# A change to a kernel

A Trainium2 kernel in raw Bass. Each change is traced through the code before it is run; then its result is given, and at the end why.

## The inputs

From the reference program:

~~~python
D_MODEL = 1024
BATCH = 1
SEQ = 1024
DEPTH = 2
DEC_BATCH = 8
DEC_SEQ = 16
PAST_LEN = 1024
CHUNK = 64
Q_BLOCK = 128
N_EVEN = (DEPTH + 1) // 2
N_ODD = DEPTH // 2
DN_ALPHA = (2.0 * DEPTH) ** 0.25
DN_BETA = (8.0 * DEPTH) ** -0.25
LN_EPS = 1e-5
NORM_EPS = 1e-6
ROPE_THETA = 500000.0
MLA_HEADS = 8
MLA_Q_LORA = 256
MLA_KV_LORA = 256
MLA_NOPE = 64
MLA_ROPE = 32
MLA_V = 64
MLA_SCALE = (MLA_NOPE + MLA_ROPE) ** -0.5
RET_HEADS = 8
RET_DK = 64
RET_DV = 64
RET_THETA = 10000.0
GLA_HEADS = 4
GLA_DK = 64
GLA_DV = 128
GLA_LOW_RANK = 16
GLA_GATE_NORM = 16.0
SWA_HEADS = 8
SWA_KV_HEADS = 2
SWA_GROUP = SWA_HEADS // SWA_KV_HEADS
SWA_HD = 64
WINDOW = 128
WINDOW_CHUNKS = WINDOW // CHUNK
SWA_ROT = SWA_HD // 4
SWA_SCALE = SWA_HD ** -0.5
D_FF = 2816
CONV_W = 3
EVEN_SIZES = (MLA_Q_LORA, MLA_KV_LORA, MLA_ROPE, RET_HEADS * RET_DK, RET_HEADS * RET_DK, RET_HEADS * RET_DV, RET_HEADS * RET_DV)
IN_EVEN = sum(EVEN_SIZES)
IN_ODD = sum(ODD_SIZES)
~~~

The reference program's inputs, by name, type and shape:

~~~text
x_prompt: float32 [1, 1024, 1024]
x_sample: float32 [8, 16, 1024]
cache_mla_ckv: float32 [1, 8, 1024, 256]
cache_mla_kpe: float32 [1, 8, 1024, 32]
state_ret: float32 [1, 8, 8, 64, 64]
state_gla: float32 [1, 8, 4, 64, 128]
cache_swa_k: float32 [1, 8, 128, 2, 64]
cache_swa_v: float32 [1, 8, 128, 2, 64]
state_ffn_conv: float32 [2, 8, 2, 5632]
w_in_even: float32 [1, 1024, 2592]
mla_q_norm: float32 [1, 256]
mla_w_uq: float32 [1, 256, 768]
mla_kv_norm: float32 [1, 256]
mla_w_ukv: float32 [1, 256, 1024]
ret_norm: float32 [1, 512]
w_out_even: float32 [1, 1024, 1024]
w_in_odd: float32 [1, 1024, 2320]
gla_w_a2: float32 [1, 16, 256]
gla_b_a: float32 [1, 256]
gla_norm: float32 [1, 512]
swa_sinks: float32 [1, 8]
w_out_odd: float32 [1, 1024, 1024]
ffn_w_up: float32 [2, 1024, 5632]
ffn_conv_w: float32 [2, 3, 5632]
ffn_conv_b: float32 [2, 5632]
ffn_w_down: float32 [2, 2816, 1024]
ln_mix_g: float32 [2, 1024]
ln_mix_b: float32 [2, 1024]
ln_ffn_g: float32 [2, 1024]
ln_ffn_b: float32 [2, 1024]
~~~

## The kernel

This version passes the check below. Parts that the changes do not touch are left out, as marked.

~~~python
from contextlib import contextmanager
import numpy as np
import concourse.bass as bass
from concourse import mybir
F = mybir.dt.float32
R = mybir.dt.float32r
ACT = mybir.ActivationFunctionType
ALU = mybir.AluOpType
AX = mybir.AxisListType
P = 128
D = 1024
KD = D // P
# ... lines 13 to 90 left out
    def wait(self, pe, k, i=0):
# ... lines 92 to 104 left out
def phase_latents(c, M):
# ... lines 106 to 113 left out
    names = ("hi", "w_hi", "x_lo", "w_lo_pool", "w_lo_dve", "projected", "evacuated", "transposed", "latT_ready", "kpe_projected", "kpe_ready",
             "squares", "rstd", "normed", "consts", "stored", "dve", "act", "new_kept")
    (xh, wh, xlo, wlp, wlv, prj, ev, tr, tev, kp, kr, rs_in, rs_out, nd, ld, outs, dch, ach, kept) = (c.sem("lat_" + n) for n in names)
# ... lines 117 to 134 left out
    with nc.Block() as block:
        @block.sync
        def _(sp):
# ... lines 138 to 145 left out
            sp.wait_ge(nd, NT)
# ... lines 147 to 158 left out
        def _(pe):
# ... lines 160 to 167 left out
            def transposes(t):
                pe.wait_ge(nd, t + 1)
# ... lines 170 to 249 left out
        def _(dve):
# ... lines 251 to 263 left out
            def norm(n):
                dve.wait_ge(rs_out, n + 1)
                for t in range(HALVES[n].start, HALVES[n].stop):
# ... lines 267 to 270 left out
                    last.then_inc(nd, 1)
# ... lines 272 to 287 left out
            dve.wait_ge(nd, NT)
            nc.vector.tensor_copy(M.ckv_s[:], lat[:, TP, 256:512]).then_inc(kept, 1)
def phase_mla_prompt(c, M):
# ... lines 291 to 305 left out
    ORDER = (0, 3, 1, 4, 2, 5, 6, 7)
# ... lines 307 to 774 left out
        self.POOL, self.DVE = (0, 1, 2, 4, 5), (3, 6, 7)
# ... lines 776 to 795 left out
def phase_linear(c, block, ret, X, G):
# ... lines 797 to 826 left out
    S = c.sb(tag + "_state", [DK, 3, P])
# ... lines 828 to 836 left out
    names = ("consts", "chunk_used", "qk_ready", "vg_ready", "transposed", "qkT_ready", "scored", "pT_ready", "kv_done", "state_ready",
             "pv_done", "o_ready", "stats", "rstd", "turn_done", "vm_ready", "s0_loaded", "stored", "s1_ready", "dve", "act", "zeroed", "s0_used", "sc_ready", "s1_stored")
# ... lines 839 to 846 left out
    if True:
# ... lines 848 to 1057 left out
        def _(dve):
# ... lines 1059 to 1127 left out
            def centre(i, tiles):
                dve.wait_ge(orr, 9 * i + tiles[-1] + 1)
                if i + 1 < TURNS:
                    dve.wait_ge(pv, 9 * i + 9)
                    dve.sem_inc(s0u, 1)
                o = outputs_of(i, tiles).rearrange("p t (h d) -> p t h d", h=HH)
                if ret:
                    link(nc.vector.tensor_reduce(out=heads(tiles), in_=o, axis=AX.X, op=ALU.add))
                    link(nc.vector.tensor_scalar(heads(tiles), heads(tiles), -1.0 / dv, None, ALU.mult))
                    link(nc.vector.tensor_tensor(o, o, stats_of(tiles), ALU.add))
# ... lines 1138 to 1151 left out
            def norm_late(part):
                if part == 0:
                    centre(TURNS - 1, LATE)
# ... lines 1155 to 1164 left out
            for s in range(TILES + 2):
# ... lines 1166 to 1182 left out
                if s >= NT + 3:
                    i, p = (s - 3) // NT - 1, (s - 3) % NT
                    if p == 0:
                        centre(i, range(NT))
# ... lines 1187 to 1190 left out
                if s == TILES - 3:
                    centre(TURNS - 1, EARLY)
# ... lines 1193 to 1196 left out
def phase_swa(c, G, N):
# ... lines 1198 to 1230 left out
    ORDER = (TP,) + tuple(range(TP))
# ... lines 1232 to 1681 left out
class Norm:
    def __init__(self, c, tag, gain, bias, order=tuple(range(NT))):
# ... lines 1684 to 1689 left out
        names = ("eps", "stats", "std", "rstd", "normed", "scaled", "x_ready")
        self.ep, self.var, self.std, self.rs, self.nd, self.gd, self.xr = (c.sem(tag + s) for s in names)
# ... lines 1692 to 1695 left out
    def stats(self, dve, link, n):
        x, nc = self.row(n), self.nc
        for q in range(2):
            last = nc.vector.bn_stats(self.sts[:, q, :], x[:, q * 512:(q + 1) * 512])
        link(last)
        link(nc.vector.bn_aggr(self.mv[:, n % 2, :], self.sts[:].rearrange("p a b -> p (a b)")))
        dve.sem_inc(self.var, 1)
# ... lines 1703 to 1711 left out
    def rstd(self, dve, link, n):
        nc, mv = self.nc, self.mv
        dve.wait_ge(self.std, n + 1)
        link(nc.vector.reciprocal(mv[:, n % 2, 1:2], mv[:, n % 2, 1:2]))
        link(nc.vector.tensor_scalar(self.nb[:, n % 2:n % 2 + 1], mv[:, n % 2, 0:1], mv[:, n % 2, 1:2], -1.0, ALU.mult, ALU.mult))
        dve.sem_inc(self.rs, 1)
    def centre(self, dve, link, n, gain):
        x = self.row(n)
        link(self.nc.vector.scalar_tensor_tensor(x, x, self.mv[:, n % 2, 0:1], gain, ALU.subtract, ALU.mult))
    def finish(self, dve, link, n, bias, done):
        mv = self.mv[:, n % 2, 1:2]
        dve.wait_ge(self.std, n + 1)
        link(self.nc.vector.reciprocal(mv, mv))
        for b in range(2):
            x = self.row(n)[:, b * 512:(b + 1) * 512]
            last = self.nc.vector.scalar_tensor_tensor(x, x, mv, bias[b], ALU.mult, ALU.add)
        last.then_inc(done, 1)
    def normalise(self, act, n):
        act.wait_ge(self.rs, n + 1)
        x = self.row(n)
        self.nc.scalar.activation(x, x, ACT.Identity, bias=self.nb[:, n % 2:n % 2 + 1], scale=self.mv[:, n % 2, 1:2]).then_inc(self.nd, 1)
    def scale(self, pool, n):
        pool.wait_ge(self.nd, n + 1)
# ... lines 1735 to 1740 left out
def phase_trunk(c, block, layer, m, L, N):
# ... lines 1742 to 1782 left out
    ORDER = (TP, 0, 1, 2, 3, 4, 5, 6, 7)
# ... lines 1784 to 1790 left out
    def g_at(i, x):
        return (0 if x == 4 else P + x * P) if i in (M5, M3) else x * P
    def d_operand(g, i, k):
        return d12[g][k][:] if i in (M5, M6) else draw(k, {M2: 2, M3: 3, M1: 0, M7: 3, M4: 2}[i])
    def draw_row(k, odd):
        if k in draw_at:
            return draw_at[k][:, 2 * odd:2 * odd + 2, :]
        at = (0, 1, None, 2, 3)[k]
        return draw_xT[:, 4 * (at % 2) + 2 * odd:4 * (at % 2) + 2 * odd + 2, 576 * (at // 2):576 * (at // 2) + 512]
    mnorm = Norm(c, tag + "m_", mgb[:, 0, :], mgb[:, 1, :])
    fnorm = Norm(c, tag + "f_", fg[:], fb[:], ORDER)
    resid = A["x_in"] if layer == 0 else A["x1"]
    dst = A["x1"] if layer == 0 else A["o_y"]
    flat = lambda a, b: PS[:, a:b, :].rearrange("p b n -> p (b n)")
    names = ("gb_loaded", "x_used", "mix_transposed", "mixT_hi", "mixT_ready", "last_half", "projected",
             "x_transposed", "xT_hi", "xT_ready", "dve")
    (gl_, xu, mt, mh, ml, lh, om, xt, xh, xlo, dch) = (c.sem(tag + s) for s in names)
    xl = [c.sem(f"{tag}x_loaded{s}") for s in range(2)]
    xk = [c.sem(f"{tag}x_kept{t}") for t in range(0, NT, 2)]
    names = ("consts", "a_loaded", "b_loaded", "up_hi", "up_split", "up_done", "u_taken",
             "xT_kept", "t_ready", "t_hi", "t_lo", "w_sums", "w_hi", "w_lo", "product", "act_taken", "u11_taken", "dve_taken",
             "c0_ready", "conv_done", "halo_ready", "state_kept", "silu_done", "gated", "g_copied", "g_ready", "conv_link", "g_link",
             "s3_stored", "s24_stored", "odd_stored", "even_stored")
    (cl, la, lb, uh, us, um, ur, xf, tq, th, tl, sd, wh, wl, pr, ea, e11, ev,
     c0, cvd, hl, sk, si, gd, gc, gr, cch, gch, st3, st24, sto, ste) = (c.sem(tag + s) for s in names)
    names = ("g_hi", "g_lo", "d_sums", "d_hi", "d_lo", "b12_hi", "b12_lo", "rest_used", "step_done", "down_done", "added",
             "stored", "y_stored", "odd_normed", "norm_rows_in_psum")
    (ah, al, ts, bh, bl, b2h, b2l, ra, ds, dm, ad, outs, ys, fodd, rp) = (c.sem(tag + s) for s in names)
    if more:
        fxt, fxh, fxlo = (c.sem(tag + s) for s in ("fx_transposed", "fxT_hi", "fxT_ready"))
    gld = [c.sem(f"{tag}g{n}_loaded") for n in range(6)]
    dld = [c.sem(f"{tag}d{n}_loaded") for n in range(6)]
    rld = [c.sem(f"{tag}rest{n}_loaded") for n in range(2)]
    lab = (la, lb)
    LAST = NJ - 1
    STD = 2
    LOOP = NJ - STD - 2
    ORDER0 = ((1, 0), (1, 1), (0, 0), (0, 1), (1, 2), (1, 3), (0, 2), (0, 3))
    ORDER1 = tuple((ab, g) for ab in (1, 0) for g in range(4))
    BANK0 = (0, 1, 0, 1, 2, 3, 2, 3)
    BANK1 = (0, 1, 2, 3, 0, 1, 2, 3)
    END = 14 * (LAST - STD)
    M2, M5, M3, M1, M6, M7, M4 = range(7)
    WITH_SAMPLE = (M2, M5, M3, M1)
    ONTO = (M3, M6, M7, M4)
    STEPS = [(g, i, k) for g in range(2) for i in range(7) for k in range(len(GROUPS[g]))]
    AT_STEP = {x: n for n, x in enumerate(STEPS)}
    LAST_PRODUCT = AT_STEP[1, M4, 0]
    ends_product = lambda n: STEPS[n][2] == len(GROUPS[STEPS[n][0]]) - 1
    inner_steps = lambda n: len([x for x in range(n + 1) if not ends_product(x)])
    SUMS_IN = lambda g, i: {M3: (M6,), M1: (M7, M4) if g else (M7,), M6: () if g else (M4,)}.get(i, ())
    SUMS = [(g, x, k) for g in range(2) for i in range(7) for k in range(len(GROUPS[g])) for x in ((M5,) if i == M2 else SUMS_IN(g, i))]
    SUMMED_BY = {x: n + 1 for n, x in enumerate(SUMS)}
    tiles_of = lambda i: 5 if i in WITH_SAMPLE else 4
    PIECES = [(g, i, x) for g in range(2) for i in range(7) for x in range(tiles_of(i))]
    DONE = {x: n + 1 for n, x in enumerate(PIECES)}
    TAKEN = {x: n + 1 for n, x in enumerate(x for x in PIECES if x[1:] != (M5, 4))}
    FIRST_REST = AT_STEP[1, M2, 0]
    REST_STEPS = {FIRST_REST + x: n for n, x in enumerate((1, 2, 5, 6, 10, 11, 15, 16, 20))}
    def after(n):
        g, i, k = STEPS[n]
        return AT_STEP.get((g, i + 1, k) if i < M4 else (g + 1, 0, k))
    def before(n):
        g, i, k = STEPS[n]
        return AT_STEP.get((g, i - 1, k) if i else (g - 1, M4, k))
    def turn(g, i, x):
        return 15 * g + (0 if i == M2 else 5 if i in (M5, M3) else 10) + x
    def last_taken(n):
        g, r = divmod(n, 15)
        return TAKEN[(g, M2, r) if r < 5 else (g, M3, r - 5) if r < 10 else (g, M1, 4) if r == 14 else (g, M4, r - 10)]
    def step_over(eng, n):
        g, i, _ = STEPS[n]
        if ends_product(n):
            eng.wait_ge(dm, DONE[g, i, tiles_of(i) - 1])
        else:
            eng.wait_ge(ds, inner_steps(n))
    f_banks = lambda n: (1, 3, 1, 3, 6, 4, 2, 6, 4)[n]
    gain_rows = flat(6, 8)
    bias_rows = (PS[:, 5, :], PS[:, 0, :])
    if more:
# ... lines 1871 to 1879 stand in the diff
        if not isinstance(v, int) or v > 0:
            eng.wait_ge(sem, v)
    def pick(ap, j):
        return ap[j] if isinstance(j, int) else one(ap, j)
    def cols(j, a, n):
        return slice(j * a, j * a + n) if isinstance(j, int) else bass.ds(j * a, n)
    def col4(j, n):
        return slice(4 * j + n, 4 * j + n + 1) if isinstance(j, int) else bass.ds(4 * j + n, 1)
    def tile(t):
        return slice(t * P, (t + 1) * P)
    def by_k(ap):
        return ap.rearrange("p (k n) -> p k n", n=P)
    PLACE = (0, 576, 128, 704, 256, 832, 384, 960)
    def placed(x, ks, t):
        if t < TP:
            return x[:, ks, PLACE[t]:PLACE[t] + P]
        return x[:, ks, :].rearrange("p k (g n) -> p k g n", g=2)[:, :, :, 512:576]
    def mixT(part, ks, t):
        return (xTh, xTl)[part][:, ks, PLACE[t]:PLACE[t] + P] if t < TP else mx8[:, part, ks]
    def from_k(ap, t):
        return by_k(ap) if t < TP else ap.rearrange("p (k g n) -> p k g n", g=2, n=64)
    WIDTH = (256, 320)
    AT = (0, 256)
    prompt_u = lambda ab, p, g: u[:, ab, 2 + 512 * p:514 + 512 * p].rearrange("p (s g n) -> p s g n", s=2, g=2)[:, :, g]
    sample_u = lambda ab, g: u[:, ab, US:].rearrange("p (b t) -> p b t", b=NB)[:, 4 * g:4 * g + 4, 2:]
    as_prompt = lambda ap: ap[:, 0:256].rearrange("p (s n) -> p s n", s=2)
    as_sample = lambda ap: ap[:, 256:320].rearrange("p (b t) -> p b t", b=4)
    def to_u(ab, p, g, op):
        last = op(prompt_u(ab, p, g), as_prompt)
        return op(sample_u(ab, g), as_sample) if p else last
    x_banks = lambda t: 4 if t == NT - 2 else 6
    SUMMED = slice(0, 3), slice(3, 4)
    def whole(g, kh, ks=slice(0, 4)):
        x = XM[:, 0:TP, :].rearrange("p (t g) n -> p t g n", g=2)[:, :, g, 512 * kh:512 * kh + 512]
        return x.rearrange("p t (k n) -> p t k n", n=P)[:, :, ks]
    def ends(g, kh, ks=slice(0, 4)):
        return XM[:, TP, 512 * kh:512 * kh + 512].rearrange("p (k g n) -> p k g n", g=2, n=64)[:, ks, g]
    def in_tiles(ap):
        return ap[:, :, 0:512].rearrange("p k (t n) -> p t k n", n=P)
    X11, X12, X21, X22 = ([x[:, 4 * kh:4 * kh + 4, 576 * g:576 * g + 576] for x in (xTh, xTl)] for kh, g in ((0, 0), (0, 1), (1, 0), (1, 1)))
    T1x = X12
    T2x, T3x, T4x = ([x[:, hl_] for hl_ in range(2)] for x in (T2, T3, T4))
    A11, S2, A12, S3, S1, A22, S4 = range(7)
    PRODUCTS = ((A11, X11), (S2, T2x), (A12, X21), (S3, T3x), (S1, T1x), (A22, T4x), (S4, X22))
    BANK_OF = (0, 2, 0, 4, 6, 2, 6)
    both = lambda ap: ap.rearrange("p b (s n) -> p b s n", n=P)
    both_u = lambda ab, g: u[:, ab, 2:2 + SEQ].rearrange("p (b s g n) -> p b s g n", b=2, s=2, g=2)[:, :, :, g]
    if True:
        @block.sync
        def _(sp):
            def raw(j, order=(0, 1)):
                for ab in order:
                    sp.dma_start(wraw[:, ab, :], pick(A["w_up"][layer, :, ab], j)).then_inc(lab[ab], 16)
            def keep_x(t):
                sp.wait_ge(mnorm.xr, t + 1)
                sp.dma_start(A["x_mid"][layer][t], XM[:, t, :]).then_inc(xk[t // 2], 16)
            def store_even(j, p):
                sp.wait_ge(gr, j + 1)
                sp.dma_start(pick(A["g_mid"][layer], p)[:, 3328:3840], cv[:, 1, 2:514]).then_inc(st3, 16)
            def store_odd(j, p):
                sp.wait_ge(gr, j + 1)
                sp.wait_ge(gc, j + 1)
                to = pick(A["g_mid"][layer], p)
                sp.dma_start(to[:, 1792:3840].rearrange("p (h n) -> p h n", h=2)[:, :, 0:512],
                             cv[:, 1, 2:2 + SEQ].rearrange("p (h n) -> p h n", h=2)).then_inc(st24, 16)
                sp.dma_start(to[:, 1152:3456].rearrange("p (h n) -> p h n", h=2)[:, :, 0:512],
                             cv[:, 0, 2:2 + SEQ].rearrange("p (h n) -> p h n", h=2)).then_inc(sto, 16)
                sp.dma_start(to[:, 0:1152], gf[:, 0:1152]).then_inc(ste, 16)
                sp.dma_start(to[:, 1664:1792], gf[:, 1152:1280]).then_inc(ste, 16)
            def next_raw(w):
                sp.wait_ge(wl, 7 * (w - STD) + A22 + 1)
                sp.wait_ge(sd, 4 * (w - STD) + 4)
                raw(w + 1)
            def load_x(t):
                sp.dma_start(xin[:, t % 2, :], resid[t]).then_inc(xl[t % 2], 16)
            m.load(sp, 7)
            for t in range(2):
                m.split(sp, 4 + t)
                load_x(t)
            for half, n in enumerate(("ln_mix_g", "ln_mix_b")):
# ... lines 1960 to 2050 left out
            for n in STORE_ORDER:
# ... lines 2052 to 2056 left out
        def _(pool):
# ... lines 2058 to 2135 left out
            for n in range(LAST_PRODUCT):
# ... lines 2137 to 2139 left out
                if (g, i, k) == (1, M6, 3):
                    pool.wait_ge(gl_, 64)
                    fnorm.scale(pool, 0)
                if (g, i, k) == (1, M7, 0):
                    fnorm.add_bias(pool, nc.gpsimd, 0)
                if (g, i, k) == (1, M7, 1):
                    fnorm.scale(pool, 1)
                if (g, i, k) == (1, M7, 2):
                    fnorm.add_bias(pool, nc.gpsimd, 1)
            for n in range(2, NT - len(WHOLE)):
                fnorm.scale(pool, n)
                fnorm.add_bias(pool, nc.gpsimd, n)
# ... lines 2152 to 2157 left out
        def _(pe):
# ... lines 2159 to 2258 left out
            def f_t(n):
# ... lines 2260 to 2262 left out
                elif n == 4:
                    pe.wait_ge(fodd, len(WHOLE))
# ... lines 2265 to 2334 left out
        def _(act):
# ... lines 2336 to 2548 left out
            for n in range(LAST_PRODUCT):
# ... lines 2550 to 2560 left out
                if (g, i, k) == (1, M6, 0):
                    fnorm.early_root(act)
                if (g, i, k) == (1, M6, 1):
                    fnorm.root(act, 0)
                if (g, i, k) == (1, M6, 2):
                    fnorm.normalise(act, 0)
                if (g, i, k) == (1, M6, 3):
                    act.wait_ge(gl_, 64)
                    act.wait_ge(ad, TAKEN[1, M1, 4])
                    nc.scalar.activation(gain_rows, fg[:], ACT.Copy)
                if (g, i, k) == (1, M6, 4):
                    for b in range(2):
                        nc.scalar.activation(bias_rows[b], fb[:, b * 512:(b + 1) * 512], ACT.Copy).then_inc(rp, 1)
                if (g, i, k) == (1, M7, 0):
                    fnorm.root(act, 1)
                if (g, i) == (1, M7) and 1 <= k <= 3:
                    fnorm.normalise(act, k)
                    fnorm.root(act, k + 1)
# ... lines 2579 to 2589 left out
            fnorm.normalise(act, 4)
            for n in (5, 6):
                fnorm.root(act, n)
                if not by_dve(n):
                    fnorm.normalise(act, n)
            if more:
                f_hi(0)
            fnorm.root(act, 7)
            fnorm.root(act, 8)
# ... lines 2599 to 2606 left out
        def _(dve):
            link = Chain(dve, dch)
            mnorm.set_eps(dve)
            fnorm.set_eps(dve)
# ... lines 2611 to 2629 left out
            for t in range(NT):
# ... lines 2631 to 2642 left out
                mnorm.stats(dve, link, t)
                mnorm.rstd(dve, link, t)
# ... lines 2645 to 2794 left out
                n = GROUPS[g][k]
                dve.wait_ge(b2h, n + 1)
                nc.vector.tensor_tensor(b12[n % 2][:, 1, :], draw(k, 1), f32(b12[n % 2][:, 0, :]), ALU.subtract).then_inc(b2l, 1)
            def take_product(g, i, x):
                t = TP if x == 4 else x if i in (M2, M3, M1, M6) else 4 + x
                half = 1 if i in (M3, M6) or i in (M5, M7) else 0
                fresh = g == 0 and i in (M2, M5, M3, M4)
                dve.wait_ge(dm, DONE[g, i, x])
                out, src = XM[:, t, 512 * half:512 * half + 512], PS[:, turn(g, i, x) % 8, :]
                if fresh:
                    nc.vector.tensor_copy(out, src).then_inc(ad, 1)
                else:
                    nc.vector.tensor_tensor(out, out, src, ALU.add).then_inc(ad, 1)
            def take_products(g, i):
                tiles = range(4 if i == M5 else tiles_of(i))
                if (g, i) != (0, M2):
                    dve.wait_ge(ad, TAKEN[g, i, 0] - 1)
                if g:
                    dve.wait_ge(ra, len([x for x in REST_STEPS if x < AT_STEP[g, i + 1, 0] - 1]))
                for x in tiles:
                    take_product(g, i, x)
            def add_rest(n, r):
                g, i, _ = STEPS[n]
                t = ORDER[r]
                dve.wait_ge(rld[r % 2], 16 * (r // 2 + 1))
                dve.wait_ge(ad, TAKEN[g, i, 3 if i == M5 else tiles_of(i) - 1] if ends_product(n) else TAKEN[g, i, 0] - 1)
                nc.vector.scalar_tensor_tensor(XM[:, t, :], rest[r % 2][:], ALPHA, XM[:, t, :], ALU.mult, ALU.add).then_inc(ra, 1)
            LATE_CONV = {(0, M5, 0): (1, 1), (0, M5, 2): (1, 0), (0, M3, 0): (0, 1), (0, M3, 2): (0, 0)}
            window(LAST, ((),) * 4)
            g_lo(0)
            g_lo(1)
            take_12(LAST)
            g_lo(2)
            d_sum(0, M5, 0)
            for n in range(3, 6):
                g_lo(n)
            for n in range(LAST_PRODUCT):
                g, i, k = STEPS[n]
                if ends_product(n):
                    take_products(g, i)
                if i == M4 and g == 0 and k == len(GROUPS[0]) - 1:
                    d_sum(1, M5, 0)
                if i == M2 and k + 1 < len(GROUPS[g]):
                    d_sum(g, M5, k + 1)
                for x in SUMS_IN(g, i):
                    d_sum(g, x, k)
                if after(n) is not None:
                    g_lo(after(n))
                if (g, i, k) in LATE_CONV:
                    conv(LAST, *LATE_CONV[g, i, k])
                if (g, i, k) == (0, M1, 1):
                    gate(LAST, 1)
                if i == M2 and k >= len(GROUPS[g]) - 2:
                    b12_lo(g, k - len(GROUPS[g]) + 2)
                if i == M5 and k + 2 < len(GROUPS[g]):
                    b12_lo(g, k + 2)
                if n in REST_STEPS:
                    add_rest(n, REST_STEPS[n])
                if (g, i, k) == (1, M6, 0):
                    dve.wait_ge(ad, TAKEN[1, M1, 4])
                    dve.wait_ge(ra, 1)
                    fnorm.stats(dve, link, 0)
                if (g, i, k) == (1, M6, 2):
                    fnorm.rstd(dve, link, 0)
                if (g, i, k) == (1, M6, 4):
                    dve.wait_ge(ra, NT)
                    dve.wait_ge(ad, TAKEN[1, M6, 0])
                    fnorm.stats(dve, link, 1)
                if (g, i) == (1, M7) and k <= 3:
                    fnorm.rstd(dve, link, k + 1)
                    if k < 3:
                        dve.wait_ge(ad, TAKEN[1, M6, k + 1])
                        fnorm.stats(dve, link, k + 2)
            def f_lo(n):
                dve.wait_ge(fxh, n + 1)
                nc.vector.tensor_tensor(xTl[:, :, tile(ORDER[n])], by_k(flat(f_banks(n), f_banks(n) + 2)), f32(xTh[:, :, tile(ORDER[n])]), ALU.subtract).then_inc(fxlo, 1)
            def f_take(x):
                take_product(1, M4, x)
                dve.wait_ge(ad, TAKEN[1, M4, x])
            dve.wait_ge(rp, 2)
# ... lines 2875 to 2889 stand in the diff
                dve.wait_ge(bl, len(STEPS))
                f_lo(0)
            fnorm.finish(dve, link, 7, bias_rows, fodd)
            fnorm.centre(dve, link, 8, gain_rows)
            if more:
                f_lo(1)
            fnorm.finish(dve, link, 8, bias_rows, fodd)
            if more:
                for n in range(2, NT):
                    f_lo(n)
class Bag:
    pass
def build(nc, A, mask_columns, stages=99):
    c = Ctx(nc, A)
    c.at = mask_columns
    c.xTh = c.sb("xT_hi", [P, KD, TOK], R)
    c.xTl = c.sb("xT_lo", [P, KD, TOK], R)
    c.XM = c.sb("x_or_mix", [P, NT, D])
    c.ident = c.sb("ident", [P, P])
    c.PS = nc.alloc_psum_tensor("psum", [P, 8, 512], F)
    c.masks = c.sb("masks", list(A["masks"].shape))
    def run(phase, *args):
        with nc.cleanup_on_exit():
            phase(c, *args)
    aligned = lambda: (nc.sbuf_base + 31) // 32 * 32
    W = Bag()
    W.w = Split(c, "retw", KD, 512, lambda i, k: A["w_ret"][i, k], base=aligned())
    W.prj, W.raw = c.sem("ret_projected"), 6
    with nc.cleanup_on_exit():
        M = Bag()
        M.latT = c.sb("latT", [P, 4, TOK])
        M.KT = c.sb("mla_kT", [P, TOK + 512])
        M.T = c.sb("mla_tab", [P, TOK])
        M.ckv_s = c.sb("ckv_new", [P, 256])
        M.wq = c.sb("mla_wq", [P, 2, 2, P])
        M.wk = c.sb("mla_wk", [P, 2, 2, NOPE])
        M.wl = c.sem("mla_w_loaded")
        M.kl = [c.sem(f"cacheT_loaded{b}") for b in range(2)]
        run(phase_latents, M)
        M.qabs = c.sb("q_abs", [P, 2, MLA_H, P])
        M.qpe = c.sb("q_pe", [P, MLA_H, P])
        M.wuv = c.sb("w_uv", [P, 2, 512])
        M.cache_end = c.sb("cacheT_end", [P, 512])
        if stages > 1:
            run(phase_mla_prompt, M)
        if stages > 2:
            run(phase_mla_sample, M, W)
    N = Bag()
    N.start = aligned() + 32
    N.w = Split(c, "swaw", KD, 400, lambda i, k: A["w_swa"][1, k], base=N.start + 18944, halves=N.start + 33792)
    N.ld, N.hi, N.lo = (c.sem("swaw_first_" + n) for n in ("loaded", "hi", "lo"))
    with nc.cleanup_on_exit():
        c.sb("ret_pad", [P, max(aligned() - nc.sbuf_base, 4) // 4])
        X = MixWeights(c, 0, aligned())
        with nc.Block() as block:
            phase_trunk(c, block, 0, X, phase_linear(c, block, True, X, W), N)
    with nc.cleanup_on_exit():
        G = Bag()
        G.dec = c.sb("gla_dec", [64, 96])
        G.decs = c.sb("gla_decs", [64, 32])
        c.sb("gla_pad", [P, max(aligned() - nc.sbuf_base, 4) // 4])
        base = aligned()
        G.eB = c.sb("gla_eB", [P, NT, 256])
        G.eN = c.sb("gla_eN", [P, NT, 256])
        G.w = Split(c, "glaw", KD, 384, lambda i, k: A["w_gla"][i, k], base=aligned())
        G.prj = c.sem("gla_projected")
        run(phase_swa, G, N)
        X = MixWeights(c, 1, base)
        with nc.Block() as block:
            phase_trunk(c, block, 1, X, phase_linear(c, block, False, X, G), None)
def rope_angles(pos, dim, theta):
    inv = (np.float32(1.0) / (np.float32(theta) ** (np.arange(0, dim, 2, dtype=np.float32) / np.float32(dim)))).astype(np.float32)
    ang = pos.astype(np.float32)[:, None] * inv[None, :]
    return np.cos(ang).astype(np.float32), np.sin(ang).astype(np.float32)
def constants():
    tok = np.arange(P)
    pos = np.concatenate([np.arange(SEQ), np.tile(PAST + np.arange(ST), NB)])
    stream = tok // ST
    out = {"ident": np.eye(P, dtype=np.float32)}
    m = {}
# ... lines 2970 to 3120 left out
~~~

## The check

Each version is built for the chip and then run in the instruction-level simulator with its race detector on. The run must end, and the outputs must be finite and agree with the reference within bounds. A version can fail by a data race, a semaphore race, a deadlock, NaN or inf, wrong values, a read of memory that it has not written, or a refusal by the build. The simulator fills memory that was never written with NaN and refuses most reads of bytes that still belong to an earlier tile.

## Change 1, to the kernel above

~~~diff
--- before.py
+++ after.py
@@ -1871,9 +1871,9 @@
         assert m.base == N.start, (m.base, N.start)
         nraw = [m.at(f"{tag}next_raw{k}", (8192, 9792, 31744)[k] if k < 3 else 90112 + 1600 * (k - 3), [P, 400]) for k in range(KD)]
     next_raw_of = lambda k: nraw[k][:]
-    WHOLE = (6, 7, 8)
+    WHOLE = (5, 6, 7, 8)
     by_dve = lambda n: n in WHOLE
-    STORE_ORDER = (0, 1, 2, 3, 6, 4, 7, 5, 8)
+    STORE_ORDER = (0, 1, 2, 3, 5, 6, 4, 7, 8)
     def normed(n):
         return (fodd if by_dve(n) else fnorm.xr), len([x for x in range(n + 1) if by_dve(x) == by_dve(n)])
     def ge(eng, sem, v):
@@ -2875,15 +2875,16 @@
             f_take(0)
             fnorm.stats(dve, link, 5)
             f_take(1)
-            fnorm.rstd(dve, link, 5)
             fnorm.stats(dve, link, 6)
+            fnorm.centre(dve, link, 5, gain_rows)
+            fnorm.finish(dve, link, 5, bias_rows, fodd)
+            f_take(2)
+            dve.wait_ge(fodd, 1)
+            fnorm.stats(dve, link, 7)
             fnorm.centre(dve, link, 6, gain_rows)
-            f_take(2)
-            dve.wait_ge(fnorm.nd, 6)
-            fnorm.stats(dve, link, 7)
             fnorm.finish(dve, link, 6, bias_rows, fodd)
             f_take(3)
-            dve.wait_ge(fodd, 1)
+            dve.wait_ge(fodd, 2)
             fnorm.stats(dve, link, 8)
             fnorm.centre(dve, link, 7, gain_rows)
             if more:
~~~

### Trace

1. Hunks in order.
- `WHOLE` grows from (6,7,8) to (5,6,7,8). This moves `by_dve`, `normed`, the Pool range `NT - len(WHOLE)` and the PE wait `len(WHOLE)` on `fodd`.
- `STORE_ORDER` becomes (0,1,2,3,5,6,4,7,8).
- In the DVE tail, `fnorm.rstd(5)` is removed, `centre(5)` and `finish(5)` are added, and `stats(6)` now comes straight after `f_take(1)`. `wait_ge(fnorm.nd, 6)` becomes `wait_ge(fodd, 1)`, and the later `fodd` wait becomes 2. Touched: `mv[:, n % 2]`, `nb`, XM rows, and semaphores `var`, `std`, `rs`, `nd`, `xr`, `fodd`.

2. `fodd` counts. `finish` runs for n = 5, 6, 7, 8, giving increments 1, 2, 3, 4. `normed(5)` = (fodd, 1), `normed(6)` = (fodd, 2), `normed(7)` = 3, `normed(8)` = 4. PE's `pe.wait_ge(fodd, len(WHOLE))` asks for 4, which is reached. DVE does `f_lo(1)` before `finish(8)`, but that uses fxh 2, hence f_t(1), not f_t(4). `STORE_ORDER` is a permutation of 0..8. No stall appears here.

3. Pool and ACT counts. Pool runs n = 0, 1 in its loop, then range(2, 5), so `nd` waits reach 5. ACT's normalise covers 0..3 in the loop and then 4; `if not by_dve(n)` skips 5 and 6. `nd` ends at 5, and no printed wait asks for 6. `rstd` runs for 0..4, so `rs` reaches 5, which is what normalise(4) needs. PE's `xr` waits are left out, so their threshold cannot be tested.

4. Rows and PSUM. `row(5)` is XM tile ORDER[5] = 4, completed by `f_take(0)` with its `ad` wait; `row(6)` is tile 5, completed by `f_take(1)`. `centre(5)` reads `gain_rows` (banks 6, 7) and `finish(5)` reads `bias_rows` (banks 5, 0), written by ACT before `rp` reaches 2; `dve.wait_ge(rp, 2)` precedes them. The M4 turns 25..28 use banks 1..4, disjoint from those. Each scalar_tensor_tensor has one PSUM tensor input plus an SBUF one, which the Trainium skill's PSUM page permits (at most one tensor input from PSUM).

5. `mv` slot 1. Who reads slot 1 before stats(5) overwrites it? normalise(3) does. `fnorm.rstd(dve, link, 4)` at (1, M7, 3) waits `std` >= 5, from root(4), which ACT issues after normalise(3) in its strict FIFO. Closed on that chain. Next, stats(7) overwrites slot 1 after `dve.wait_ge(fodd, 1)`, and finish(5) had waited `std` >= 6. Closed.

6. `mv` slot 0. stats(6) runs `bn_aggr(self.mv[:, 0, :])`. The previous users on ACT are root(4) and `fnorm.normalise(act, 4)`, which reads `scale=self.mv[:, 0, 1:2]`. Is normalise(4) ordered before stats(6)? In the old order, `rstd(5)` sat between: it waits `std` >= 6, the increment of root(5), which ACT issues after `fnorm.normalise(act, 4)`. That wait goes with the removed line. The new sequence is f_take(0), stats(5), f_take(1), stats(6). The printed body of `stats` waits on no ACT semaphore.

7. Can f_take(1) supply the order? It waits `dm` >= DONE[1, M4, 1] (PE) and `ad` (DVE itself). The ACT instructions from normalise(4) onward are root(5..8) and `f_hi` when `more`. M4's product needs operands split from gated data, not a normalised row. In layer 1 `more` is false and there is no next transposition. `rp` 2 was signalled at (1, M6, 4), well before. `std` was last observed by DVE at 5, from root(4), which precedes normalise(4). That shows rstd(4) ready, not that normalise(4) has read its scale. The only new `std` >= 6 wait is in finish(5), after stats(6). No printed wait closes the pair. The omitted ACT lines precede normalise(4) and cannot prove it complete.

8. Consequence. The DVE write of mean and variance to `mv[:, 0, :]` is unordered with the ACT read of the reciprocal deviation for row 4. If the write wins, row 4 is scaled by row 6's variance. `nb[:, 0:1]` is not rewritten, since rstd(6) is never called.

9. Remaining slot: stats(8) writes slot 0 after `dve.wait_ge(fodd, 2)`, which follows finish(6) and its `std` >= 7. Closed. finish(5)'s chained reciprocal writes slot 1 after root(5). Closed.

10. Ranking: the unordered `mv` slot 0 access is present in both layers on the printed lines. Wrong values in row 4 would be only a timing-dependent result of it. The counts show no deadlock. Forecast: the race detector reports stats(6) against normalise(4).

Verdict before the run: it fails with a data race (chance of passing: 7 in 100).

### Result

The version failed with a data race.

~~~text
RaceCondition: Single-core race (core 0)
WRITE(tk0_f_mv) without proper synchronization with prior op READ(tk0_f_mv) which is Activation instruction #1201, but this WRITE is only synchronized with Activation instructions through #1200.
Prior Instruction I-12267 : ACT Activation wait:S[tk0_f_rstd]>=5 out=[dt.float32@x_or_mix_set+3072:[[9216, 128], [1, 1024]]] in=[dt.float32@x_or_mix_set+3072:[[9216, 128], [1, 1024]], dt.float32@tk0_f_negmean_set:[[2, 128], [1, 1]], dt.float32@tk0_f_mv_set+1:[[4, 128], [1, 1]], 0] func=ActivationFunctionType.Identity  update:S[tk0_f_normed]++1
Current Instruction I-13466 : DVE BNStatsAggregate wait:S[tk0_dve]>=80 out=[dt.float32@tk0_f_mv_set:[[4, 128], [1, 2]]] in=[dt.float32@tk0_f_sts_set:[[12, 128], [1, 12]]]  update:S[tk0_dve]++1
~~~

## Trying a fix

Step 6 found it: the `BNStatsAggregate` of `stats(6)` (I-13466) writes `tk0_f_mv` slot 0 with DVE ordered only through Activation #1200, while `normalise(4)` (I-12267, #1201) reads it. The repair must supply `nd` >= 5, that read's own increment, before `stats(6)`.

~~~diff
--- before.py
+++ after.py
@@ -2876,4 +2876,5 @@
             fnorm.stats(dve, link, 5)
             f_take(1)
+            dve.wait_ge(fnorm.nd, 5)
             fnorm.stats(dve, link, 6)
             fnorm.centre(dve, link, 5, gain_rows)
~~~

`normalise` runs for rows 0 to 4, so `nd` reaches 5 exactly when `normalise(4)` has read `mv` slot 0. That needs `rs` 5 from `rstd(4)`, which DVE issues earlier, so no cycle shows. The removed `rstd(5)` waited for a later ACT instruction at nearly the same place, which makes a stall unlikely. The remaining risk is in left-out store and transposition waits that count `xr` or `fodd`. Chance of passing: 88 in 100.

The patched version passed the check.

The run confirms that `dve.wait_ge(fnorm.nd, 5)` cures the fault and that the left-out `xr` and `fodd` waits stall nothing here; the patched version was not run on a chip. It gives up the overlap with `normalise(4)` of `stats(6)` and of `centre(5)`, which DVE issues behind it, and keeps the whole change. Waiting for `std` >= 6 at the same place would order the pair too, but would also wait for `root(5)`. So "must supply `nd` >= 5" above is too strict: any wait that orders `normalise(4)` before `stats(6)` would do. No hunk was tested alone.

## Why change 1 failed

The rule that decides the case comes from the message, and the Trainium skill's architecture overview agrees: engines run in parallel and synchronise only through semaphores. In the passing kernel the deleted `rstd(5)` protected `stats(6)`: its wait for `std` >= 6 needed `root(5)`, which ACT issues after `normalise(4)`. A chip is exposed to the same hazard: ACT could scale tile 3 by row 6's raw variance (not run).

The trace in hindsight. Step 6 decided it, by asking what the deleted `rstd(5)` had waited for, and step 7 found that no other printed wait replaces it. The result settles the pair on `mv` slot 0. One statement in step 7 is false: "The omitted ACT lines precede normalise(4)". Eight lines are also left out after `fnorm.root(act, 8)`, so the list "root(5..8) and `f_hi`" is not shown to be complete. Instructions after normalise(4) can order it before the write, as root(5) did in the passing kernel, but only if DVE waits, directly or through another engine, for one of their signals before stats(6). No such wait is printed, so the finding stands. Step 3 left the PE `xr` threshold open; the failing run's message does not settle it, but the patched version passed with those lines as they are. The wrong values of step 8 were not seen in a run.

To carry over. When a change deletes or moves a call that contains a wait, such as `rstd`, list which earlier accesses of other engines that wait ordered before this engine's later ones, and check that each pair that still conflicts is ordered some other way. Here the pair was the read of `mv` slot 0 by `normalise(4)` and the write by `stats(6)`.
